# A change to a kernel

A Trainium2 kernel in Tile for eight cores. Each change is traced through the code before it is run; then its result is given, and at the end why.

## The inputs

From the reference program:

~~~python
D_MODEL = 1024
BATCH = 1
SEQ = 2048
DEPTH = 1
GRID_W = 64
CTX_LEN = 256
EPS = 1e-6
MLA_HEADS = 4
MLA_Q_LORA = 256
MLA_KV_LORA = 128
MLA_NOPE = 128
MLA_ROPE = 64
MLA_V = 128
MLA_WIDTH = MLA_HEADS * MLA_V
ROPE_BASE = 10000.0
ATTN_BLOCK = 128
HG_HEADS = 4
HG_K = 128
HG_V = 64
HG_WIDTH = HG_HEADS * HG_V
HG_CHUNK = 64
FN_GROUPS = 4
FN_GROUP_DIM = 64
FN_WIDTH = FN_GROUPS * FN_GROUP_DIM
MIX_WIDTH = MLA_WIDTH + HG_WIDTH + FN_WIDTH
FFN_HIDDEN = -(-8 * D_MODEL // (3 * 256)) * 256
O_CQ = 0
O_CKV = O_CQ + MLA_Q_LORA
O_KR = O_CKV + MLA_KV_LORA
O_HQ = O_KR + MLA_ROPE
O_HFF = O_HQ + HG_HEADS * HG_K
O_HFB = O_HFF + HG_HEADS * HG_K
O_HI = O_HFB + HG_HEADS * HG_K
O_HG = O_HI + HG_WIDTH
O_FN = O_HG + HG_WIDTH
IN_WIDTH = O_FN + FN_WIDTH
kernel_name = 'hybrid_mla_hgrn2_fnet_dit'
_drawn_inputs = setup_float32
def setup_float32(seed: int = 0) -> dict:
    key = jax.random.key(0)
    ks = jax.random.split(key, 20)
    f32 = jnp.float32
    def nrm(k, shape, scale):
        return jax.random.normal(k, shape, f32) * scale
    def gain(k, shape):
        return 1.0 + 0.02 * jax.random.normal(k, shape, f32)
    return {
        'x': nrm(ks[0], (BATCH, SEQ, D_MODEL), 1.0),
        'c': nrm(ks[1], (BATCH, D_MODEL), 1.0),
        'ctx': nrm(ks[2], (BATCH, CTX_LEN, D_MODEL), 1.0),
        'c_ctx': nrm(ks[3], (D_MODEL,), 1.0),
        'w_mod': nrm(ks[4], (DEPTH, D_MODEL, 6 * D_MODEL), D_MODEL ** -0.5),
        'b_mod': nrm(ks[5], (DEPTH, 6 * D_MODEL), 0.02),
        'norm1_g': gain(ks[6], (DEPTH, D_MODEL)),
        'norm2_g': gain(ks[7], (DEPTH, D_MODEL)),
        'w_in': nrm(ks[8], (DEPTH, D_MODEL, IN_WIDTH), D_MODEL ** -0.5),
        'q_norm_g': gain(ks[9], (DEPTH, MLA_Q_LORA)),
        'w_uq': nrm(ks[10], (DEPTH, MLA_Q_LORA, MLA_HEADS * (MLA_NOPE + MLA_ROPE)), MLA_Q_LORA ** -0.5),
        'kv_norm_g': gain(ks[11], (DEPTH, MLA_KV_LORA)),
        'w_ukv': nrm(ks[12], (DEPTH, MLA_KV_LORA, MLA_HEADS * (MLA_NOPE + MLA_V)), MLA_KV_LORA ** -0.5),
        'lb_param': nrm(ks[13], (DEPTH, 2, HG_HEADS * HG_K), 1.0),
        'hg_norm_g': gain(ks[14], (DEPTH, HG_WIDTH)),
        'w_fourier': nrm(ks[15], (DEPTH, FN_WIDTH, FN_WIDTH), FN_WIDTH ** -0.5),
        'w_out': nrm(ks[16], (DEPTH, MIX_WIDTH, D_MODEL), MIX_WIDTH ** -0.5),
        'w_gate_up': nrm(ks[17], (DEPTH, D_MODEL, 2 * FFN_HIDDEN), D_MODEL ** -0.5),
        'w_down': nrm(ks[18], (DEPTH, FFN_HIDDEN, D_MODEL), FFN_HIDDEN ** -0.5),
        'final_norm_g': gain(ks[19], (D_MODEL,)),
    }
def setup_float32(seed=0):
    import zlib
    import numpy as np
    out = dict(_drawn_inputs(seed))
    spreads = {}
    factors = {'ctx': 8.0,
     'norm1_g': 7.032,
     'norm2_g': 13.646,
     'q_norm_g': 24.172,
     'kv_norm_g': 27.106,
     'hg_norm_g': 21.642,
     'final_norm_g': 22.835}
    for name, (base, spread) in spreads.items():
        noise = np.random.default_rng([zlib.crc32(name.encode()), seed]).standard_normal(out[name].shape)
        drawn = base * np.exp(spread * noise) if base else spread * noise
        out[name] = __import__('jax').numpy.asarray(drawn.astype(out[name].dtype))
    for name, factor in factors.items():
        out[name] = (out[name] * factor).astype(out[name].dtype)
    return out
def setup_inputs():
    return {k: jnp.asarray(v).astype(jnp.bfloat16) for k, v in setup_float32(0).items()}
~~~

## The kernel

This version passes the check below. Parts that the changes do not touch are left out, as marked.

~~~python
import math
from contextlib import ExitStack
import numpy as np
import concourse.bass as bass
import concourse.tile as tile
from concourse import mybir
from concourse.kernels.custom_comms.mesh import (
    tile_mesh_allgather_device,
    tile_mesh_alltoall_device,
)
F32 = mybir.dt.float32
F16 = mybir.dt.float16
BF = mybir.dt.bfloat16
ACT = mybir.ActivationFunctionType
ALU = mybir.AluOpType
AX = mybir.AxisListType
GROUPS = [list(range(8))]
ALL8 = ("core_a", "core_b", "hbm")
D = 1024
SEQ = 2048
CTX = 256
T = SEQ // 8
TC = CTX // 8
TT = T + TC
EPS = 1e-6
SCALE = 1.0 / math.sqrt(192.0)
FFN = 2816
HROW = 736
KROW = 2 * TT + 260
def input_shard_spec():
    return {
        "x": (None, ALL8, None),
        "ctx": (None, ALL8, None),
    }
def _rope_tables():
    rows = SEQ // 64
    row_pos = np.repeat(np.arange(rows, dtype=np.float32), 64)
    col_pos = np.tile(np.arange(64, dtype=np.float32), rows)
    inv = (10000.0 ** (-np.arange(0, 32, 2, dtype=np.float32) / 32.0)).astype(np.float32)
    ar = row_pos[:, None] * inv
    ac = col_pos[:, None] * inv
    ang = np.concatenate([ar, ar, ac, ac], axis=-1).astype(np.float64)
    sgn = np.tile(np.repeat(np.array([-1.0, 1.0]), 16), 2)
    t = np.stack([np.tile(np.cos(ang), (1, 4)), np.tile(np.sin(ang) * sgn, (1, 4))], 1)
    t = t.reshape(8, 2, 128, 2, 256).transpose(0, 2, 1, 3, 4)
    return np.ascontiguousarray(t.reshape(8 * 128, 2, 2, 256)).astype(np.float32)
def _dft_tables():
    k = np.arange(SEQ)
    ph = (np.outer(k, k) % SEQ) * (2.0 * np.pi / SEQ)
    c, s = np.cos(ph), np.sin(ph)
    out = np.zeros((8, 128, 16, 512), np.float16)
    for r in range(8):
        cc = c[:, r * T:(r + 1) * T].reshape(16, 128, T)
        ss = s[:, r * T:(r + 1) * T].reshape(16, 128, T)
        out[r, :, :, :T] = cc.transpose(1, 0, 2)
        out[r, :, :, T:] = ss.transpose(1, 0, 2)
    return out.reshape(8 * 128, 16, 512)
def _dft64():
    k = np.arange(64)
    ph = (np.outer(k, k) % 64) * (2.0 * np.pi / 64)
    sc = 1.0 / math.sqrt(SEQ * 64.0)
    c, s = np.cos(ph) * sc, -np.sin(ph) * sc
    out = np.zeros((128, 2, 128), np.float32)
    for g in range(2):
        sl = slice(g * 64, (g + 1) * 64)
        out[sl, 0, sl] = c
        out[sl, 1, sl] = s
    return out.astype(np.float16)
def _hg_masks():
    m = np.zeros((128, 9, 64), np.float32)
    tt = np.arange(128)
    for l in range(7):
        L = 1 << l
# ... lines 74 to 80 left out
    return m
def _dir_table():
    o = np.zeros((8 * 128, 2), np.float32)
    for u in range(8):
        o[u * 128:(u + 1) * 128, 0] = 1.0 if u < 4 else 0.0
        o[u * 128:(u + 1) * 128, 1] = 0.0 if u < 4 else 1.0
    return o
def _misc():
    o = np.zeros((128, 4, 128), np.float32)
    o[:, 0, :] = np.eye(128)
    o[:, 1, :] = np.eye(128)[::-1]
    for g in range(2):
        o[g * 64:(g + 1) * 64, 2, g * 64:(g + 1) * 64] = 1.0
    o[0:32, 3, 0:32] = np.eye(32)[::-1]
    return o
def kernel(tc: tile.TileContext, ins: dict, outs: list) -> None:
    nc = tc.nc
    V, S, P, PE = nc.vector, nc.scalar, nc.gpsimd, nc.tensor
    out = outs[0]
    pid = nc.sync.partition_id()
    import ml_dtypes
    c_rope = nc.inline_tensor(_rope_tables(), name="c_rope")
    c_dft = nc.inline_tensor(_dft_tables(), name="c_dft")
    c_d64 = nc.inline_tensor(_dft64(), name="c_d64")
# ... lines 105 to 110 left out
    with es:
        pers = es.enter_context(tc.sbuf_pool(name="pers", bufs=1))
        ring = es.enter_context(tc.sbuf_pool(name="ring", bufs=6))
        psum = es.enter_context(tc.psum_pool(name="psum", bufs=1))
        NB = {"b": 3, "h": 3, "a": 2}
        def bank(dtype=F32, cols=512, shape=None, tag="b"):
            shape = shape or [128, cols]
            return psum.tile(shape, dtype, tag=tag, name=tag, bufs=NB[tag])
        def wtile(shape):
            return ring.tile(shape, BF, tag="w", name="w")
        ld = nc.sync.dma_start
        esA = ExitStack()
        pA = esA.enter_context(tc.sbuf_pool(name="pA", bufs=1))
        esA1 = ExitStack()
        p1 = esA1.enter_context(tc.sbuf_pool(name="p1", bufs=1))
        crow = pers.tile([16, 128], BF, name="crow")
        ld(out=crow[0:8, :], in_=ins["c"][0, :].rearrange("(k p) -> k p", p=128))
        S.dma_start(out=crow[8:16, :], in_=ins["c_ctx"][:].rearrange("(k p) -> k p", p=128))
        xt = pers.tile([128, 2, D], BF, name="xt")
        for c in range(2):
            ld(out=xt[:, c, :], in_=ins["x"][0, c * 128:(c + 1) * 128, :])
        idh = pers.tile([128, 128], F16, name="idh")
        S.dma_start(out=idh[:], in_=c_f16[:, 0, :])
        wm1 = p1.tile([128, 8, 256], BF, name="wm1")
        ld(out=wm1[:], in_=ins["w_mod"][0, :, bass.ds(pid * 256, 256)].rearrange("(k p) n -> p k n", p=128))
        xc = p1.tile([TC, D], BF, name="xc")
        S.dma_start(out=xc[:], in_=ins["ctx"][0])
        bmod = p1.tile([2, 768], BF, name="bmod")
        ld(out=bmod[:, 0:256], in_=ins["b_mod"][0:1, bass.ds(pid * 256, 256)].to_broadcast([2, 256]))
        grow = p1.tile([18, 128], BF, name="grow")
        S.dma_start(out=grow[0:8, :], in_=ins["norm1_g"][0, :].rearrange("(k p) -> k p", p=128))
        idb = pers.tile([128, 4, 128], BF, name="idb")
        S.dma_start(out=idb[:], in_=c_b16[:])
        S.dma_start(out=grow[8:16, :], in_=ins["norm2_g"][0, :].rearrange("(k p) -> k p", p=128))
        S.dma_start(out=grow[16:18, :], in_=ins["hg_norm_g"][0, :].rearrange("(k p) -> k p", p=128))
        W = ins["w_in"][0].rearrange("(k p) n -> p k n", p=128)
        def load_win(a, b):
            w = wtile([128, 8, b - a])
            ld(out=w[:], in_=W[:, :, a:b])
            return w
        w0 = load_win(0, 448)
        gqr = p1.tile([128, 384], BF, name="gqr")
        ld(out=gqr[:, 0:256], in_=ins["q_norm_g"][0:1, :].to_broadcast([128, 256]))
        ld(out=gqr[:, 256:384], in_=ins["kv_norm_g"][0:1, :].to_broadcast([128, 128]))
        rope = p1.tile([128, 2, 2, 256], F32, name="rope")
        ld(out=rope[:], in_=c_rope[bass.ds(pid * 128, 128)])
        w4 = load_win(2496, 2752)
        w1 = load_win(448, 960)
        w2 = load_win(960, 1472)
        w3 = load_win(1472, 1984)
        w5 = load_win(1984, 2496)
        wuq = p1.tile([128, 2, 768], BF, name="wuq")
        ld(out=wuq[:], in_=ins["w_uq"][0].rearrange("(k p) n -> p k n", p=128))
        wukv = pA.tile([128, 4, 2, 128], BF, name="wukv")
        ld(out=wukv[:].rearrange("p a b c -> p (a b c)"), in_=ins["w_ukv"][0])
        wm2 = wtile([128, 8, 512])
        ld(out=wm2[:], in_=ins["w_mod"][0, :, bass.ds(pid * 512 + 2048, 512)].rearrange("(k p) n -> p k n", p=128))
        ld(out=bmod[:, 256:768], in_=ins["b_mod"][0:1, bass.ds(pid * 512 + 2048, 512)].to_broadcast([2, 512]))
        eps = pers.tile([128, 1], F32, name="eps")
        V.memset(eps[:], EPS)
        onesr = pers.tile([1, 128], F16, name="onesr")
        V.memset(onesr[:], 1.0)
        ident16 = idh[:]
        identb, blk64b = idb[:, 0, :], idb[:, 2, :]
        catT = pers.tile([128, 8, T], BF, name="catT")
        xn = pers.tile([128, 2, D], F32, name="xn")
        g12 = pers.tile([128, 2, D], F16, name="g12")
        I32 = mybir.dt.int32
        def rsqrt(pool, x, n, name):
            hx = pool.tile([128, n], F32, name=name + "h")
            y = pool.tile([128, n], F32, name=name + "y")
            t = pool.tile([128, n], F32, name=name + "t")
            V.tensor_scalar(x, x, EPS, None, op0=ALU.add)
            V.tensor_scalar(y[:].bitcast(I32), x.bitcast(I32), -0.5, 1597463007.0, op0=ALU.mult, op1=ALU.add)
            V.tensor_scalar(hx[:], x, -0.5, None, op0=ALU.mult)
            for _ in range(3):
                V.tensor_mul(t[:], y[:], y[:])
                V.tensor_mul(t[:], t[:], hx[:])
                V.scalar_tensor_tensor(y[:], t[:], 1.5, y[:], op0=ALU.add, op1=ALU.mult)
            return y
        cact = pers.tile([16, 128], F16, name="cact")
        S.activation(cact[:], crow[:], ACT.Silu)
        pc = bank(F16, shape=[128, 16], tag="h")
        PE.transpose(pc[:], cact[:], ident16[0:16, 0:16])
        cT = pers.tile([128, 2, 8], F16, name="cT")
        V.tensor_copy(cT[:].rearrange("p a b -> p (a b)"), pc[:])
        def mod_rows(w, n, o, name):
            pm = bank(F32, shape=[2, n], tag="h")
            for k in range(8):
                PE.matmul(pm[:], cT[:, :, k], w[:, k, :], start=(k == 0), stop=(k == 7))
            m = p1.tile([2, n], F16, name=name)
            V.tensor_add(m[:], pm[:], bmod[:, o:o + n])
            ma = p1.tile([2, 8, n], F16, name=name + "a")
            tile_mesh_allgather_device(tc, ma[:], m[:], "R p f -> S p R f", replica_groups=GROUPS)
            return ma
        mod1 = mod_rows(wm1, 256, 0, "mod1")
        ss = p1.tile([128, 3], F32, name="ss")
        V.memset(ss[:], 1.0)
        sqj = p1.tile([128, D], BF, name="sqj")
        xh = p1.tile([128, 3, D], F16, name="xh")
        for c in range(2):
            S.activation(sqj[:], xt[:, c, :], ACT.Square, scale=1.0 / 32.0, accum_out=ss[:, c:c + 1])
        S.activation(sqj[0:TC, :], xc[:], ACT.Square, scale=1.0 / 32.0, accum_out=ss[0:TC, 2:3])
        rx = rsqrt(p1, ss[:], 3, "rx")
# ... lines 215 to 228 left out
        gcol = pers.tile([128, 18], F32, name="gcol")
# ... lines 230 to 233 left out
        mcol = pers.tile([128, 16, 2], F32, name="mcol")
        V.tensor_copy(mcol[:], pmod[:])
        A1 = pers.tile([128, 8, 2], F32, name="A1")
        V.scalar_tensor_tensor(A1[:], mcol[:, 8:16, :], 1.0, gcol[:, 0:8].unsqueeze(2).to_broadcast([128, 8, 2]), op0=ALU.add, op1=ALU.mult)
        hT = p1.tile([128, 8, TT], F16, name="hT")
        for k in range(8):
# ... lines 240 to 243 left out
            else:
                S.activation(hT[:, k, 0:T], src[:, 0:T], ACT.Identity, scale=A1[:, k, 0:1], bias=mcol[:, k, 0:1])
                S.activation(hT[:, k, T:TT], src[:, T:TT], ACT.Identity, scale=A1[:, k, 1:2], bias=mcol[:, k, 1:2])
        def proj(w, c0, n=TT, m=128):
            pp = bank(F32, shape=[128, TT])
            for k in range(8):
                PE.matmul(pp[0:m, 0:n], w[:, k, c0:c0 + m], hT[:, k, 0:n], start=(k == 0), stop=(k == 7))
            return pp
        kvs = p1.tile([128, KROW], F16, name="kvs")
# ... lines 253 to 256 left out
        st = p1.tile([128, 5], F32, name="st")
        V.memset(st[:], 1.0)
        krt = p1.tile([128, 3, 64], F16, name="krt")
        krx = p1.tile([128, 2, 2, 64], F32, name="krx")
        cqn = p1.tile([128, 2, 256], F16, name="cqn")
        kvx = p1.tile([TC, 128], F16, name="kvx")
        sq1 = p1.tile([128, 256], BF, name="sq1")
# ... lines 264 to 294 left out
        kva = pA.tile([128, 8, KROW], F16, name="kva")
# ... lines 296 to 302 left out
        cq = p1.tile([128, 2, T], F16, name="cq")
        S.copy(cq[:], pt[:])
        zs = p1.tile([128, 2, 256], BF, name="zs")
        for c in range(2):
            pz = bank(F32, shape=[128, 256])
            for k in range(8):
                PE.matmul(pz[:], hT[:, k, c * 128:(c + 1) * 128], w4[:, k, :], start=(k == 0), stop=(k == 7))
            S.copy(zs[:, c, :], pz[:])
        za = pA.tile([128, 8, 512], BF, name="za")
        tile_mesh_allgather_device(tc, za[:], zs[:].rearrange("p c f -> p (c f)"), "R p f -> S p R f", replica_groups=GROUPS)
        qaT = [pA.tile([128, 512], F16, name=f"qaT{i}") for i in range(2)]
        qpe = [pA.tile([128, 512], F16, name=f"qpe{i}") for i in range(2)]
        hgs = p1.tile([128, 8, HROW], BF, name="hgs")
        P.memset(hgs[:, :, 640:HROW], 0.0)
        def rev(ap, n):
            return ap.rearrange("p (c t) -> p c t", c=n)[:, :, ::-1]
        for h in range(4):
            pp = proj(w1, h * 128, n=T)
# ... lines 321 to 344 left out
        hr = pA.tile([128, 8, HROW], BF, name="hr")
        tile_mesh_alltoall_device(tc, hr[:], hgs[:], replica_groups=GROUPS)
        zg = pA.tile([128, 2, T], BF, name="zg")
# ... lines 348 to 350 left out
        wkT = p1.tile([128, 4, 128], BF, name="wkT")
# ... lines 352 to 355 left out
        qpt = p1.tile([128, 2, 256], F16, name="qpt")
        qx = p1.tile([128, 2, 2, 256], F32, name="qx")
# ... lines 358 to 367 left out
        for hp in range(2):
# ... lines 369 to 379 left out
            qn = p1.tile([128, 512], F16, name="qn", bufs=2)
            S.copy(qn[:], pn[:])
            pa = bank()
            for hh in range(2):
                h = 2 * hp + hh
                PE.matmul(pa[:, hh * T:(hh + 1) * T], wkT[:, h, :], qn[:, hh * T:(hh + 1) * T], start=True, stop=True)
            S.copy(qaT[hp][:], pa[:])
        mod2 = mod_rows(wm2, 512, 256, "mod2")
        pmod = bank(F32, shape=[128, 16, 2], tag="a")
        for b in range(16):
            PE.matmul(pmod[:, b, :], mod2[:, 2 + b // 4, (b % 4) * 128:(b % 4 + 1) * 128], ident16[0:2, 0:2], start=True, stop=True)
        mcol2 = pers.tile([128, 16], F32, name="mcol2")
        V.tensor_copy(mcol2[:], pmod[:, :, 0])
        A2 = pers.tile([128, 8], F32, name="A2")
        V.scalar_tensor_tensor(A2[:], mcol2[:, 8:16], 1.0, gcol[:, 8:16], op0=ALU.add, op1=ALU.mult)
        for gi in range(2):
            for hf in range(2):
                pgb = bank(tag="a")
                PE.matmul(pgb[:], onesr[:], mod2[0:1, gi * 6 + hf, :], start=True, stop=True)
                S.copy(g12[:, gi, hf * 512:(hf + 1) * 512], pgb[:])
        esA1.close()
        dft = []
        for i in range(2):
            w = ring.tile([128, 8, 512], F16, tag="w", name="w")
            ld(out=w[:], in_=c_dft[bass.ds(pid * 128, 128), i * 8:(i + 1) * 8, :])
            dft.append(w)
        d64 = pA.tile([128, 2, 128], F16, name="d64")
        ld(out=d64[:], in_=c_d64[:])
        wfr = pA.tile([128, 2, 256], BF, name="wfr")
        ld(out=wfr[:], in_=ins["w_fourier"][0].rearrange("(k p) n -> p k n", p=128))
        mixT = pA.tile([128, 2, T], BF, name="mixT")
        for j in range(2):
            pf = bank()
            for tb in range(16):
                PE.matmul(pf[:], za[:, tb // 2, (tb % 2) * 256 + j * 128:(tb % 2) * 256 + (j + 1) * 128], dft[tb // 8][:, tb % 8, :], start=(tb == 0), stop=(tb == 15))
            ab = pA.tile([128, 512], BF, name="ab", bufs=2)
            V.tensor_copy(ab[:], pf[:])
            px = bank(F32, shape=[128, T])
            for i in range(2):
                PE.matmul(px[:], d64[:, i, :], ab[:, i * T:(i + 1) * T], start=(i == 0), stop=(i == 1))
            V.tensor_copy(mixT[:, j, :], px[:])
        for j in range(2):
            px = bank(F32, shape=[128, T])
            for i in range(2):
                PE.matmul(px[:], wfr[:, i, j * 128:(j + 1) * 128], mixT[:, i, :], start=(i == 0), stop=(i == 1))
            V.tensor_copy(catT[:, 6 + j, :], px[:])
        esA2 = ExitStack()
        p2 = esA2.enter_context(tc.sbuf_pool(name="p2", bufs=1, reuse_waits="tile"))
        msk = p2.tile([128, 9, 64], F32, name="msk")
        ld(out=msk[:], in_=c_mask[:])
        dirv = p2.tile([128, 2], F32, name="dirv")
        ld(out=dirv[:], in_=c_dir[bass.ds(pid * 128, 128), :])
        Aq = p2.tile([128, 16, 128], BF, name="Aq")
        oin = p2.tile([64, 16, 128], BF, name="oin")
        Uo = p2.tile([128, 24, 64], F32, name="Uo")
        Ut = p2.tile([128, 16, 64], F32, name="Ut")
        Dc = p2.tile([128, 24], F32, name="Dc")
        Dt = p2.tile([128, 24], F32, name="Dt")
        Sa = p2.tile([128, 17, 64], F32, name="Sa")
        Sb = p2.tile([128, 16, 64], BF, name="Sb")
        md, mr = dirv[:, 0:1], dirv[:, 1:2]
        def level(ap, L, half):
            return ap.rearrange("p (b two l) -> p b two l", two=2, l=L)[:, :, half, :]
        def gates(z, n, shape):
            th = p2.tile([128, 512], F32, name="th", bufs=1)
            thv = th[:, 0:n].rearrange("p (a b) -> p a b", a=shape)
            S.activation(thv, z, ACT.Tanh, scale=0.5)
            Ft = p2.tile([128, 512], F32, name="Ft", bufs=2)
            P.tensor_scalar(Ft[:, 0:n], th[:, 0:n], 0.5, 0.5, op0=ALU.mult, op1=ALU.add)
            Bk = p2.tile([128, 512], BF, name="Bk", bufs=2)
            P.tensor_scalar(Bk[:, 0:n], th[:, 0:n], -0.5, 0.5, op0=ALU.mult, op1=ALU.add)
            return Ft, Bk
        def tree(prev, n, l):
            nt = p2.tile([128, n // 2], F32, name=f"T{l}", bufs=2)
            pv_ = prev.rearrange("p (a two) -> p a two", two=2)
            P.tensor_mul(nt[:], pv_[:, :, 0], pv_[:, :, 1])
            return nt
# ... lines 457 to 459 left out
        for l in range(5):
            L = 1 << l
# ... lines 462 to 466 left out
        pb = bank(BF, shape=[32, 8, 128], tag="h")
        for c in range(8):
            PE.transpose(pb[:, c, :], Bk[:, c * 32:(c + 1) * 32], identb)
        BTc = p2.tile([32, 8, 128], BF, name="BTc")
# ... lines 471 to 476 left out
        for g in range(4):
# ... lines 478 to 483 left out
            Pd = p2.tile([128, 4, 2, 64], BF, name="Pd", bufs=2)
# ... lines 485 to 487 left out
            Pl = p2.tile([128, 7, 4, 64], BF, name="Pl", bufs=2)
# ... lines 489 to 491 left out
            for l in range(7):
                L = 1 << l
# ... lines 494 to 512 left out
            for c in range(4):
                vi = hr[:, 2 * g + c // 2, 512 + (c % 2) * 64:576 + (c % 2) * 64]
                PE.matmul(po[:, c, :], vi, Pd[:, c].rearrange("p b t -> p (b t)"), start=True, stop=False, skip_group_check=True)
                for l in range(7):
                    L = 1 << l
                    PE.matmul(level(po[:, c, :], L, 1), vi, Pl[:, l, c, :].rearrange("p (b l) -> p b l", l=L), start=False, stop=(l == 6), skip_group_check=True)
            S.copy(oin[:, 4 * g:4 * g + 4, :], po[:])
            pb = bank(BF, shape=[128, 4, 128], tag="h")
            for c in range(4):
                PE.transpose(pb[:, c, :], Bk[:, c * 128:(c + 1) * 128], identb)
            BT = p2.tile([128, 4, 128], BF, name="BT", bufs=2)
            V.tensor_copy(BT[:], pb[:])
            pu = bank(F32, shape=[128, 4, 64], tag="h")
            for c in range(4):
                vi = hr[:, 2 * g + c // 2, 512 + (c % 2) * 64:576 + (c % 2) * 64]
                PE.matmul(pu[:, c, :], BT[:, c, :], vi, start=True, stop=True)
            S.copy(Ut[:, 4 * g:4 * g + 4, :], pu[:])
        Ux = p2.tile([128, 16, 64], F32, name="Ux")
        P.tensor_scalar(Ux[:], Ut[:, ::-1, :], mr, None, op0=ALU.mult)
        V.scalar_tensor_tensor(Uo[:, 8:24, :].rearrange("p a b -> p (a b)"), Ut[:].rearrange("p a b -> p (a b)"), md, Ux[:].rearrange("p a b -> p (a b)"), op0=ALU.mult, op1=ALU.add)
        Dx = p2.tile([128, 24], F32, name="Dx")
        for a, b in ((0, 8), (8, 24)):
            V.tensor_scalar(Dx[:, a:b], Dt[:, a:b][:, ::-1], mr, None, op0=ALU.mult)
            V.scalar_tensor_tensor(Dc[:, a:b], Dt[:, a:b], md, Dx[:, a:b], op0=ALU.mult, op1=ALU.add)
        Sc = p2.tile([128, 8, 64], F32, name="Sc")
        V.tensor_copy(Sc[:, 0, :], Uo[:, 0, :])
        for j in range(1, 8):
            dst = Sc[:, j, :] if j < 7 else Sa[:, 0, :]
            V.scalar_tensor_tensor(dst, Sc[:, j - 1, :], Dc[:, j:j + 1], Uo[:, j, :], op0=ALU.mult, op1=ALU.add)
        for j in range(15):
            V.scalar_tensor_tensor(Sa[:, j + 1, :], Sa[:, j, :], Dc[:, 8 + j:9 + j], Uo[:, 8 + j, :], op0=ALU.mult, op1=ALU.add)
        P.tensor_scalar(Ux[:], Sa[:, 0:16, :][:, ::-1, :], mr, None, op0=ALU.mult)
        V.scalar_tensor_tensor(Sb[:].rearrange("p a b -> p (a b)"), Sa[:, 0:16, :].rearrange("p a b -> p (a b)"), md, Ux[:].rearrange("p a b -> p (a b)"), op0=ALU.mult, op1=ALU.add)
        osd = p2.tile([64, 8, T], BF, name="osd")
        for g in range(4):
            po = bank(F32, shape=[64, 4, 128], tag="h")
            for c in range(4):
                PE.matmul(po[:, c, :], Sb[:, 4 * g + c, :], Aq[:, 4 * g + c, :], start=True, stop=True)
            V.tensor_add(osd[:, 2 * g:2 * g + 2, :].rearrange("p a b -> p (a b)"), po[:].rearrange("p a b -> p (a b)"), oin[:, 4 * g:4 * g + 4, :].rearrange("p a b -> p (a b)"))
        orc = p2.tile([64, 8, T], BF, name="orc")
        tile_mesh_alltoall_device(tc, orc[:], osd[:], replica_groups=GROUPS)
        vctx = p2.tile([128, 2, 130], F16, name="vctx")
        P.memset(vctx[:, :, 128:130], 1.0)
        kctx = p2.tile([128, 2, 256], F16, name="kctx")
# ... lines 557 to 561 left out
        V.tensor_copy(vctx[:, :, 0:128], pvx[:])
        def keyblk(kb):
            if kb < 16:
                R, c = kb // 2, kb % 2
                return (kva[:, R, c * 128:(c + 1) * 128], kva[:, R, TT + c * 128:TT + (c + 1) * 128],
                        kva[:, R, 2 * TT + c * 130:2 * TT + c * 130 + 129])
            i = kb - 16
            return (kctx[:, 0, i * 128:(i + 1) * 128], kctx[:, 1, i * 128:(i + 1) * 128], vctx[:, i, 0:129])
        olT = p2.tile([128, 1024], BF, name="olT")
        mzs = []
        for hf in range(2):
            mz = p2.tile([128, 4, 128], F16, name=f"mz{hf}")
            P.memset(mz[:], 0.0)
            mzs.append(mz)
        for hf in range(2):
            mx = p2.tile([128, 4, 5], F32, name="mx", bufs=2)
            for qb in range(4):
                qs = slice(qb * 128, (qb + 1) * 128)
                for s in range(5):
                    ps = bank()
                    if s < 4:
                        r1, r2, nn = kva[:, 2 * s:2 * s + 2, 0:T], kva[:, 2 * s:2 * s + 2, TT:TT + T], 512
                    else:
                        r1, r2, nn = kctx[:, 0, :], kctx[:, 1, :], 256
                    PE.matmul(ps[:, 0:nn], qaT[hf][:, qs], r1, start=True, stop=False)
                    PE.matmul(ps[:, 0:nn], qpe[hf][:, qs], r2, start=False, stop=True)
                    V.tensor_reduce(mx[:, qb, s:s + 1], ps[:, 0:nn], axis=AX.X, op=ALU.max)
            m1 = p2.tile([128, 4], F32, name="m1", bufs=2)
            V.tensor_reduce(m1[:], mx[:], axis=AX.X, op=ALU.max)
            V.tensor_scalar(mzs[hf][:, :, 64], m1[:], -1.0 / 16.0, None, op0=ALU.mult)
            pmx = bank()
            for qb in range(4):
                PE.matmul(pmx[:, qb * 128:(qb + 1) * 128], mzs[hf][:, qb, :], ident16, start=True, stop=True)
            V.tensor_copy(qpe[hf][64:65, :], pmx[64:65, :])
            pacc = [bank(F32, shape=[128, 2, 129], tag="a") for _ in range(2)]
            for kb in range(18):
# ... lines 598 to 601 left out
                Et = p2.tile([128, 512], BF, name="Et", bufs=6)
# ... lines 603 to 605 left out
            for i in range(2):
                rs = p2.tile([128, 2, 1], F32, name="rs", bufs=2)
                V.reciprocal(rs[:], pacc[i][:, :, 128:129])
                ol = p2.tile([128, 2, 128], BF, name="ol", bufs=2)
# ... lines 610 to 620 left out
        o4 = p2.tile([128, 2, T], F32, name="o4")
# ... lines 622 to 626 left out
        sq4 = p2.tile([128, 2, T], BF, name="sq4")
# ... lines 628 to 630 left out
        rr = p2.tile([128, 2, T], F32, name="rr")
        S.activation(rr[:].rearrange("p a b -> p (a b)"), pr[:], ACT.Ln, scale=1.0 / 64.0, bias=eps[:])
        S.activation(rr[:], rr[:], ACT.Exp, scale=-0.5)
        for j in range(2):
            V.scalar_tensor_tensor(rr[:, j, :], rr[:, j, :], gcol[:, 16 + j:17 + j], zg[:, j, :], op0=ALU.mult, op1=ALU.mult)
        V.tensor_mul(catT[:, 4:6, :], o4[:], rr[:])
        wo = []
        for i in range(2):
            w = wtile([128, 8, 512])
            ld(out=w[:], in_=ins["w_out"][0, :, i * 512:(i + 1) * 512].rearrange("(k p) n -> p k n", p=128))
            wo.append(w)
        order = [6, 7, 4, 5, 0, 1, 2, 3]
        for c in range(2):
            for i in range(2):
                py = bank()
                for n_, k in enumerate(order):
                    PE.matmul(py[:], catT[:, k, c * 128:(c + 1) * 128], wo[i][:, k, :], start=(n_ == 0), stop=(n_ == 7))
                sl = slice(i * 512, (i + 1) * 512)
                V.tensor_mul(xn[:, c, sl], py[:], g12[:, 0, sl])
# ... lines 650 to 652 left out
        esB = ExitStack()
        pB = esB.enter_context(tc.sbuf_pool(name="pB", bufs=1, reuse_waits="tile"))
        fng = pB.tile([128, D], BF, name="fng")
        ld(out=fng[:], in_=ins["final_norm_g"][:].unsqueeze(0).to_broadcast([128, D]))
        h2T = pB.tile([128, 8, T], F16, name="h2T")
        s2 = pB.tile([128, 2], F32, name="s2")
        xh2 = pB.tile([128, 2, D], F16, name="xh2")
        sq2 = pB.tile([128, D], BF, name="sq2")
# ... lines 661 to 664 left out
        for k2 in range(4):
            pt = bank(F16, shape=[128, 2, T])
            for kk in range(2):
# ... lines 668 to 670 left out
                if kk == 0:
                    V.tensor_scalar(h2T[:, k, :], pt[:, kk, :], A2[:, k:k + 1], mcol2[:, k:k + 1], op0=ALU.mult, op1=ALU.add)
                else:
                    S.activation(h2T[:, k, :], pt[:, kk, :], ACT.Identity, scale=A2[:, k:k + 1], bias=mcol2[:, k:k + 1])
        Wg = ins["w_gate_up"][0].rearrange("(k p) n -> p k n", p=128)
        Wd = ins["w_down"][0].rearrange("(k p) n -> p k n", p=128)
        pd = [bank(tag="a"), bank(tag="a"), bank(tag="h"), bank(tag="h")]
        actT = pB.tile([128, 22, T], BF, name="actT")
        wd = pB.tile([128, 22, D], BF, name="wd")
        LATE = 10
        def down(c, hb):
            for i in range(2):
                PE.matmul(pd[2 * c + i][:], actT[:, hb, c * 128:(c + 1) * 128], wd[:, hb, i * 512:(i + 1) * 512], start=(hb == 0), stop=(hb == 21))
        for q in range(11):
            w = wtile([128, 8, 2, 256])
            ld(out=w[:, :, 0, :], in_=Wg[:, :, q * 256:(q + 1) * 256])
            ld(out=w[:, :, 1, :], in_=Wg[:, :, FFN + q * 256:FFN + (q + 1) * 256])
            if q % 2 == 0:
                nb = min(4, 22 - 2 * q)
                ld(out=wd[:, 2 * q:2 * q + nb, :], in_=Wd[:, 2 * q:2 * q + nb, :])
            for b in range(2):
                hb = 2 * q + b
# ... lines 693 to 696 left out
                sg = pB.tile([128, T], BF, name="sg", bufs=3)
# ... lines 698 to 702 left out
        s3 = pB.tile([128, 2, 2], F32, name="s3")
        sm = pB.tile([128, 2], F32, name="sm")
        og = out[0].rearrange("(r c p) d -> p c r d", r=8, c=2)
        for c in range(2):
# ... lines 707 to 709 left out
            xg = pB.tile([128, D], F32, name="xg", bufs=2)
            t2 = pB.tile([128, D], F32, name="t2", bufs=2)
# ... lines 712 to 719 left out
            fo = pB.tile([128, D], BF, name="fo", bufs=2)
            S.activation(fo[:, 0:512], xg[:, 0:512], ACT.Copy, scale=r3[:])
            V.tensor_scalar(fo[:, 512:1024], xg[:, 512:1024], r3[:], None, op0=ALU.mult)
            rec = pB.tile([128, 8, D], BF, name=f"rec{c}")
# ... lines 724 to 728 left out
~~~

## The check

Each version is built for the chip and then run in the instruction-level simulator with its race detector on. The run must end, and the outputs must be finite and agree with the reference within bounds. A version can fail by a data race, a semaphore race, a deadlock, NaN or inf, wrong values, a read of memory that it has not written, or a refusal by the build. The simulator fills memory that was never written with NaN and refuses most reads of bytes that still belong to an earlier tile. Tile gives a tile its slot at its first write; tiles of one tag take their slots in the order in which the code first writes them, while other ready work may be reordered; a deadlock over slots is found when the kernel is built.

## Change 1, to the kernel above

~~~diff
--- before.py
+++ after.py
@@ -123,20 +123,24 @@
         pA = esA.enter_context(tc.sbuf_pool(name="pA", bufs=1))
         esA1 = ExitStack()
         p1 = esA1.enter_context(tc.sbuf_pool(name="p1", bufs=1))
+        eps = pers.tile([128, 1], F32, name="eps")
+        V.memset(eps[:], EPS)
+        warm = pers.tile([128, 1], F32, name="warm")
+        S.activation(warm[:], eps[:], ACT.Silu)
         crow = pers.tile([16, 128], BF, name="crow")
         ld(out=crow[0:8, :], in_=ins["c"][0, :].rearrange("(k p) -> k p", p=128))
-        S.dma_start(out=crow[8:16, :], in_=ins["c_ctx"][:].rearrange("(k p) -> k p", p=128))
-        xt = pers.tile([128, 2, D], BF, name="xt")
-        for c in range(2):
-            ld(out=xt[:, c, :], in_=ins["x"][0, c * 128:(c + 1) * 128, :])
+        ld(out=crow[8:16, :], in_=ins["c_ctx"][:].rearrange("(k p) -> k p", p=128))
         idh = pers.tile([128, 128], F16, name="idh")
         S.dma_start(out=idh[:], in_=c_f16[:, 0, :])
+        xt = pers.tile([128, 2, D], BF, name="xt")
+        ld(out=xt[:, 0, :], in_=ins["x"][0, 0:128, :])
+        xc = p1.tile([TC, D], BF, name="xc")
+        S.dma_start(out=xc[:], in_=ins["ctx"][0])
         wm1 = p1.tile([128, 8, 256], BF, name="wm1")
         ld(out=wm1[:], in_=ins["w_mod"][0, :, bass.ds(pid * 256, 256)].rearrange("(k p) n -> p k n", p=128))
-        xc = p1.tile([TC, D], BF, name="xc")
-        S.dma_start(out=xc[:], in_=ins["ctx"][0])
-        bmod = p1.tile([2, 768], BF, name="bmod")
-        ld(out=bmod[:, 0:256], in_=ins["b_mod"][0:1, bass.ds(pid * 256, 256)].to_broadcast([2, 256]))
+        ld(out=xt[:, 1, :], in_=ins["x"][0, 128:256, :])
+        bmod = p1.tile([2, 256], BF, name="bmod")
+        ld(out=bmod[:], in_=ins["b_mod"][0:1, bass.ds(pid * 256, 256)].to_broadcast([2, 256]))
         grow = p1.tile([18, 128], BF, name="grow")
         S.dma_start(out=grow[0:8, :], in_=ins["norm1_g"][0, :].rearrange("(k p) -> k p", p=128))
         idb = pers.tile([128, 4, 128], BF, name="idb")
@@ -144,8 +148,10 @@
         S.dma_start(out=grow[8:16, :], in_=ins["norm2_g"][0, :].rearrange("(k p) -> k p", p=128))
         S.dma_start(out=grow[16:18, :], in_=ins["hg_norm_g"][0, :].rearrange("(k p) -> k p", p=128))
         W = ins["w_in"][0].rearrange("(k p) n -> p k n", p=128)
-        def load_win(a, b):
+        def load_win(a, b, gate=None):
             w = wtile([128, 8, b - a])
+            if gate is not None:
+                V.tensor_copy(w[0:1, 0, 0:1], gate)
             ld(out=w[:], in_=W[:, :, a:b])
             return w
         w0 = load_win(0, 448)
@@ -154,20 +160,6 @@
         ld(out=gqr[:, 256:384], in_=ins["kv_norm_g"][0:1, :].to_broadcast([128, 128]))
         rope = p1.tile([128, 2, 2, 256], F32, name="rope")
         ld(out=rope[:], in_=c_rope[bass.ds(pid * 128, 128)])
-        w4 = load_win(2496, 2752)
-        w1 = load_win(448, 960)
-        w2 = load_win(960, 1472)
-        w3 = load_win(1472, 1984)
-        w5 = load_win(1984, 2496)
-        wuq = p1.tile([128, 2, 768], BF, name="wuq")
-        ld(out=wuq[:], in_=ins["w_uq"][0].rearrange("(k p) n -> p k n", p=128))
-        wukv = pA.tile([128, 4, 2, 128], BF, name="wukv")
-        ld(out=wukv[:].rearrange("p a b c -> p (a b c)"), in_=ins["w_ukv"][0])
-        wm2 = wtile([128, 8, 512])
-        ld(out=wm2[:], in_=ins["w_mod"][0, :, bass.ds(pid * 512 + 2048, 512)].rearrange("(k p) n -> p k n", p=128))
-        ld(out=bmod[:, 256:768], in_=ins["b_mod"][0:1, bass.ds(pid * 512 + 2048, 512)].to_broadcast([2, 512]))
-        eps = pers.tile([128, 1], F32, name="eps")
-        V.memset(eps[:], EPS)
         onesr = pers.tile([1, 128], F16, name="onesr")
         V.memset(onesr[:], 1.0)
         ident16 = idh[:]
@@ -175,18 +167,12 @@
         catT = pers.tile([128, 8, T], BF, name="catT")
         xn = pers.tile([128, 2, D], F32, name="xn")
         g12 = pers.tile([128, 2, D], F16, name="g12")
-        I32 = mybir.dt.int32
+        mhalf = pers.tile([128, 8], F32, name="mhalf")
+        V.memset(mhalf[:], -0.5)
         def rsqrt(pool, x, n, name):
-            hx = pool.tile([128, n], F32, name=name + "h")
-            y = pool.tile([128, n], F32, name=name + "y")
-            t = pool.tile([128, n], F32, name=name + "t")
-            V.tensor_scalar(x, x, EPS, None, op0=ALU.add)
-            V.tensor_scalar(y[:].bitcast(I32), x.bitcast(I32), -0.5, 1597463007.0, op0=ALU.mult, op1=ALU.add)
-            V.tensor_scalar(hx[:], x, -0.5, None, op0=ALU.mult)
-            for _ in range(3):
-                V.tensor_mul(t[:], y[:], y[:])
-                V.tensor_mul(t[:], t[:], hx[:])
-                V.scalar_tensor_tensor(y[:], t[:], 1.5, y[:], op0=ALU.add, op1=ALU.mult)
+            y = pool.tile([128, n], F32, name=name)
+            P.tensor_scalar(y[:], x, EPS, None, op0=ALU.add)
+            P.tensor_tensor(out=y[:], in0=y[:], in1=mhalf[:, 0:n], op=ALU.pow)
             return y
         cact = pers.tile([16, 128], F16, name="cact")
         S.activation(cact[:], crow[:], ACT.Silu)
@@ -194,16 +180,27 @@
         PE.transpose(pc[:], cact[:], ident16[0:16, 0:16])
         cT = pers.tile([128, 2, 8], F16, name="cT")
         V.tensor_copy(cT[:].rearrange("p a b -> p (a b)"), pc[:])
-        def mod_rows(w, n, o, name):
+        def mod_rows(w, n, b, m, ma):
             pm = bank(F32, shape=[2, n], tag="h")
             for k in range(8):
                 PE.matmul(pm[:], cT[:, :, k], w[:, k, :], start=(k == 0), stop=(k == 7))
-            m = p1.tile([2, n], F16, name=name)
-            V.tensor_add(m[:], pm[:], bmod[:, o:o + n])
-            ma = p1.tile([2, 8, n], F16, name=name + "a")
-            tile_mesh_allgather_device(tc, ma[:], m[:], "R p f -> S p R f", replica_groups=GROUPS)
-            return ma
-        mod1 = mod_rows(wm1, 256, 0, "mod1")
+            V.tensor_add(m, pm[:], b)
+            tile_mesh_allgather_device(tc, ma, m, "R p f -> S p R f", replica_groups=GROUPS)
+        modr = p1.tile([2, 256], F16, name="modr")
+        mod1 = p1.tile([2, 8, 256], F16, name="mod1")
+        mod_rows(wm1, 256, bmod[:], modr[:], mod1[:])
+        mg = modr[0:1, 0:1]
+        w4 = load_win(2496, 2752, mg)
+        w1 = load_win(448, 960, mg)
+        w2 = load_win(960, 1472, mg)
+        w3 = load_win(1472, 1984, mg)
+        w5 = load_win(1984, 2496, mg)
+        wuq = p1.tile([128, 2, 768], BF, name="wuq")
+        V.tensor_copy(wuq[0:1, 0, 0:1], mg)
+        ld(out=wuq[:], in_=ins["w_uq"][0].rearrange("(k p) n -> p k n", p=128))
+        wukv = pA.tile([128, 4, 2, 128], BF, name="wukv")
+        V.tensor_copy(wukv[0:1, 0, 0, 0:1], mg)
+        ld(out=wukv[:].rearrange("p a b c -> p (a b c)"), in_=ins["w_ukv"][0])
         ss = p1.tile([128, 3], F32, name="ss")
         V.memset(ss[:], 1.0)
         sqj = p1.tile([128, D], BF, name="sqj")
@@ -310,6 +307,15 @@
             S.copy(zs[:, c, :], pz[:])
         za = pA.tile([128, 8, 512], BF, name="za")
         tile_mesh_allgather_device(tc, za[:], zs[:].rearrange("p c f -> p (c f)"), "R p f -> S p R f", replica_groups=GROUPS)
+        dft = []
+        for i in range(2):
+            w = ring.tile([128, 8, 512], F16, tag="w", name="w")
+            ld(out=w[:], in_=c_dft[bass.ds(pid * 128, 128), i * 8:(i + 1) * 8, :])
+            dft.append(w)
+        d64 = pA.tile([128, 2, 128], F16, name="d64")
+        ld(out=d64[:], in_=c_d64[:])
+        wfr = pA.tile([128, 2, 256], BF, name="wfr")
+        ld(out=wfr[:], in_=ins["w_fourier"][0].rearrange("(k p) n -> p k n", p=128))
         qaT = [pA.tile([128, 512], F16, name=f"qaT{i}") for i in range(2)]
         qpe = [pA.tile([128, 512], F16, name=f"qpe{i}") for i in range(2)]
         hgs = p1.tile([128, 8, HROW], BF, name="hgs")
@@ -384,7 +390,34 @@
                 h = 2 * hp + hh
                 PE.matmul(pa[:, hh * T:(hh + 1) * T], wkT[:, h, :], qn[:, hh * T:(hh + 1) * T], start=True, stop=True)
             S.copy(qaT[hp][:], pa[:])
-        mod2 = mod_rows(wm2, 512, 256, "mod2")
+        esA1.close()
+        mixT = pA.tile([128, 2, T], BF, name="mixT")
+        for j in range(2):
+            pf = bank()
+            for tb in range(16):
+                PE.matmul(pf[:], za[:, tb // 2, (tb % 2) * 256 + j * 128:(tb % 2) * 256 + (j + 1) * 128], dft[tb // 8][:, tb % 8, :], start=(tb == 0), stop=(tb == 15))
+            ab = pA.tile([128, 512], BF, name="ab", bufs=2)
+            S.copy(ab[:], pf[:])
+            px = bank(F32, shape=[128, T])
+            for i in range(2):
+                PE.matmul(px[:], d64[:, i, :], ab[:, i * T:(i + 1) * T], start=(i == 0), stop=(i == 1))
+            S.copy(mixT[:, j, :], px[:])
+        for j in range(2):
+            px = bank(F32, shape=[128, T])
+            for i in range(2):
+                PE.matmul(px[:], wfr[:, i, j * 128:(j + 1) * 128], mixT[:, i, :], start=(i == 0), stop=(i == 1))
+            V.tensor_copy(catT[:, 6 + j, :], px[:])
+        hg1 = hr[0:1, 0, 0:1]
+        def gated(w):
+            V.tensor_copy(w[0:1].rearrange("p a b -> p (a b)")[:, 0:1], hg1)
+        wm2 = wtile([128, 8, 512])
+        gated(wm2)
+        ld(out=wm2[:], in_=ins["w_mod"][0, :, bass.ds(pid * 512 + 2048, 512)].rearrange("(k p) n -> p k n", p=128))
+        bmod2 = pA.tile([2, 512], BF, name="bmod2")
+        ld(out=bmod2[:], in_=ins["b_mod"][0:1, bass.ds(pid * 512 + 2048, 512)].to_broadcast([2, 512]))
+        mod2r = pA.tile([2, 512], F16, name="mod2r")
+        mod2 = ring.tile([2, 8, 512], F16, tag="w", name="w")
+        mod_rows(wm2, 512, bmod2[:], mod2r[:], mod2[:])
         pmod = bank(F32, shape=[128, 16, 2], tag="a")
         for b in range(16):
             PE.matmul(pmod[:, b, :], mod2[:, 2 + b // 4, (b % 4) * 128:(b % 4 + 1) * 128], ident16[0:2, 0:2], start=True, stop=True)
@@ -397,32 +430,21 @@
                 pgb = bank(tag="a")
                 PE.matmul(pgb[:], onesr[:], mod2[0:1, gi * 6 + hf, :], start=True, stop=True)
                 S.copy(g12[:, gi, hf * 512:(hf + 1) * 512], pgb[:])
-        esA1.close()
-        dft = []
+        wo = []
         for i in range(2):
-            w = ring.tile([128, 8, 512], F16, tag="w", name="w")
-            ld(out=w[:], in_=c_dft[bass.ds(pid * 128, 128), i * 8:(i + 1) * 8, :])
-            dft.append(w)
-        d64 = pA.tile([128, 2, 128], F16, name="d64")
-        ld(out=d64[:], in_=c_d64[:])
-        wfr = pA.tile([128, 2, 256], BF, name="wfr")
-        ld(out=wfr[:], in_=ins["w_fourier"][0].rearrange("(k p) n -> p k n", p=128))
-        mixT = pA.tile([128, 2, T], BF, name="mixT")
-        for j in range(2):
-            pf = bank()
-            for tb in range(16):
-                PE.matmul(pf[:], za[:, tb // 2, (tb % 2) * 256 + j * 128:(tb % 2) * 256 + (j + 1) * 128], dft[tb // 8][:, tb % 8, :], start=(tb == 0), stop=(tb == 15))
-            ab = pA.tile([128, 512], BF, name="ab", bufs=2)
-            V.tensor_copy(ab[:], pf[:])
-            px = bank(F32, shape=[128, T])
-            for i in range(2):
-                PE.matmul(px[:], d64[:, i, :], ab[:, i * T:(i + 1) * T], start=(i == 0), stop=(i == 1))
-            V.tensor_copy(mixT[:, j, :], px[:])
-        for j in range(2):
-            px = bank(F32, shape=[128, T])
-            for i in range(2):
-                PE.matmul(px[:], wfr[:, i, j * 128:(j + 1) * 128], mixT[:, i, :], start=(i == 0), stop=(i == 1))
-            V.tensor_copy(catT[:, 6 + j, :], px[:])
+            w = wtile([128, 8, 512])
+            gated(w)
+            ld(out=w[:], in_=ins["w_out"][0, :, i * 512:(i + 1) * 512].rearrange("(k p) n -> p k n", p=128))
+            wo.append(w)
+        Wg = ins["w_gate_up"][0].rearrange("(k p) n -> p k n", p=128)
+        def load_gu(q, early):
+            w = wtile([128, 8, 2, 256])
+            if early:
+                V.tensor_copy(w[0:1, 0, 0, 0:1], hg1)
+            ld(out=w[:, :, 0, :], in_=Wg[:, :, q * 256:(q + 1) * 256])
+            ld(out=w[:, :, 1, :], in_=Wg[:, :, FFN + q * 256:FFN + (q + 1) * 256])
+            return w
+        gul = [load_gu(q, True) for q in range(4)]
         esA2 = ExitStack()
         p2 = esA2.enter_context(tc.sbuf_pool(name="p2", bufs=1, reuse_waits="tile"))
         msk = p2.tile([128, 9, 64], F32, name="msk")
@@ -435,7 +457,6 @@
         Ut = p2.tile([128, 16, 64], F32, name="Ut")
         Dc = p2.tile([128, 24], F32, name="Dc")
         Dt = p2.tile([128, 24], F32, name="Dt")
-        Sa = p2.tile([128, 17, 64], F32, name="Sa")
         Sb = p2.tile([128, 16, 64], BF, name="Sb")
         md, mr = dirv[:, 0:1], dirv[:, 1:2]
         def level(ap, L, half):
@@ -521,34 +542,32 @@
             for c in range(4):
                 PE.transpose(pb[:, c, :], Bk[:, c * 128:(c + 1) * 128], identb)
             BT = p2.tile([128, 4, 128], BF, name="BT", bufs=2)
-            V.tensor_copy(BT[:], pb[:])
+            S.copy(BT[:], pb[:])
             pu = bank(F32, shape=[128, 4, 64], tag="h")
             for c in range(4):
                 vi = hr[:, 2 * g + c // 2, 512 + (c % 2) * 64:576 + (c % 2) * 64]
                 PE.matmul(pu[:, c, :], BT[:, c, :], vi, start=True, stop=True)
             S.copy(Ut[:, 4 * g:4 * g + 4, :], pu[:])
         Ux = p2.tile([128, 16, 64], F32, name="Ux")
-        P.tensor_scalar(Ux[:], Ut[:, ::-1, :], mr, None, op0=ALU.mult)
+        S.activation(Ux[:], Ut[:, ::-1, :], ACT.Copy, scale=mr)
         V.scalar_tensor_tensor(Uo[:, 8:24, :].rearrange("p a b -> p (a b)"), Ut[:].rearrange("p a b -> p (a b)"), md, Ux[:].rearrange("p a b -> p (a b)"), op0=ALU.mult, op1=ALU.add)
         Dx = p2.tile([128, 24], F32, name="Dx")
         for a, b in ((0, 8), (8, 24)):
             V.tensor_scalar(Dx[:, a:b], Dt[:, a:b][:, ::-1], mr, None, op0=ALU.mult)
             V.scalar_tensor_tensor(Dc[:, a:b], Dt[:, a:b], md, Dx[:, a:b], op0=ALU.mult, op1=ALU.add)
-        Sc = p2.tile([128, 8, 64], F32, name="Sc")
-        V.tensor_copy(Sc[:, 0, :], Uo[:, 0, :])
-        for j in range(1, 8):
-            dst = Sc[:, j, :] if j < 7 else Sa[:, 0, :]
-            V.scalar_tensor_tensor(dst, Sc[:, j - 1, :], Dc[:, j:j + 1], Uo[:, j, :], op0=ALU.mult, op1=ALU.add)
-        for j in range(15):
-            V.scalar_tensor_tensor(Sa[:, j + 1, :], Sa[:, j, :], Dc[:, 8 + j:9 + j], Uo[:, 8 + j, :], op0=ALU.mult, op1=ALU.add)
-        P.tensor_scalar(Ux[:], Sa[:, 0:16, :][:, ::-1, :], mr, None, op0=ALU.mult)
-        V.scalar_tensor_tensor(Sb[:].rearrange("p a b -> p (a b)"), Sa[:, 0:16, :].rearrange("p a b -> p (a b)"), md, Ux[:].rearrange("p a b -> p (a b)"), op0=ALU.mult, op1=ALU.add)
+        Sa = p2.tile([128, 24, 64], F32, name="Sa")
+        V.tensor_copy(Sa[:, 0, :], Uo[:, 0, :])
+        for j in range(1, 23):
+            V.scalar_tensor_tensor(Sa[:, j, :], Sa[:, j - 1, :], Dc[:, j:j + 1], Uo[:, j, :], op0=ALU.mult, op1=ALU.add)
+        S.activation(Ux[:], Sa[:, 7:23, :][:, ::-1, :], ACT.Copy, scale=mr)
+        V.scalar_tensor_tensor(Sb[:].rearrange("p a b -> p (a b)"), Sa[:, 7:23, :].rearrange("p a b -> p (a b)"), md, Ux[:].rearrange("p a b -> p (a b)"), op0=ALU.mult, op1=ALU.add)
         osd = p2.tile([64, 8, T], BF, name="osd")
         for g in range(4):
             po = bank(F32, shape=[64, 4, 128], tag="h")
+            PE.matmul(po[:], identb[0:64, 0:64], oin[:, 4 * g:4 * g + 4, :], start=True, stop=False, skip_group_check=True)
             for c in range(4):
-                PE.matmul(po[:, c, :], Sb[:, 4 * g + c, :], Aq[:, 4 * g + c, :], start=True, stop=True)
-            V.tensor_add(osd[:, 2 * g:2 * g + 2, :].rearrange("p a b -> p (a b)"), po[:].rearrange("p a b -> p (a b)"), oin[:, 4 * g:4 * g + 4, :].rearrange("p a b -> p (a b)"))
+                PE.matmul(po[:, c, :], Sb[:, 4 * g + c, :], Aq[:, 4 * g + c, :], start=False, stop=True, skip_group_check=True)
+            (S.copy if g % 2 else V.tensor_copy)(osd[:, 2 * g:2 * g + 2, :].rearrange("p a b -> p (a b)"), po[:].rearrange("p a b -> p (a b)"))
         orc = p2.tile([64, 8, T], BF, name="orc")
         tile_mesh_alltoall_device(tc, orc[:], osd[:], replica_groups=GROUPS)
         vctx = p2.tile([128, 2, 130], F16, name="vctx")
@@ -574,9 +593,10 @@
             P.memset(mz[:], 0.0)
             mzs.append(mz)
         for hf in range(2):
-            mx = p2.tile([128, 4, 5], F32, name="mx", bufs=2)
+            mx = p2.tile([128, 4, 1152], BF, name="mx", bufs=1)
             for qb in range(4):
                 qs = slice(qb * 128, (qb + 1) * 128)
+                sc = p2.tile([128, 2304], BF, name="sc", bufs=2)
                 for s in range(5):
                     ps = bank()
                     if s < 4:
@@ -585,9 +605,12 @@
                         r1, r2, nn = kctx[:, 0, :], kctx[:, 1, :], 256
                     PE.matmul(ps[:, 0:nn], qaT[hf][:, qs], r1, start=True, stop=False)
                     PE.matmul(ps[:, 0:nn], qpe[hf][:, qs], r2, start=False, stop=True)
-                    V.tensor_reduce(mx[:, qb, s:s + 1], ps[:, 0:nn], axis=AX.X, op=ALU.max)
+                    S.copy(sc[:, s * 512:s * 512 + nn], ps[:, 0:nn])
+                V.tensor_max(mx[:, qb, :], sc[:, 0:1152], sc[:, 1152:2304])
+            for w_ in (576, 288, 144, 72):
+                V.tensor_max(mx[:, :, 0:w_], mx[:, :, 0:w_], mx[:, :, w_:2 * w_])
             m1 = p2.tile([128, 4], F32, name="m1", bufs=2)
-            V.tensor_reduce(m1[:], mx[:], axis=AX.X, op=ALU.max)
+            V.tensor_reduce(m1[:], mx[:, :, 0:72], axis=AX.X, op=ALU.max)
             V.tensor_scalar(mzs[hf][:, :, 64], m1[:], -1.0 / 16.0, None, op0=ALU.mult)
             pmx = bank()
             for qb in range(4):
@@ -634,11 +657,6 @@
         for j in range(2):
             V.scalar_tensor_tensor(rr[:, j, :], rr[:, j, :], gcol[:, 16 + j:17 + j], zg[:, j, :], op0=ALU.mult, op1=ALU.mult)
         V.tensor_mul(catT[:, 4:6, :], o4[:], rr[:])
-        wo = []
-        for i in range(2):
-            w = wtile([128, 8, 512])
-            ld(out=w[:], in_=ins["w_out"][0, :, i * 512:(i + 1) * 512].rearrange("(k p) n -> p k n", p=128))
-            wo.append(w)
         order = [6, 7, 4, 5, 0, 1, 2, 3]
         for c in range(2):
             for i in range(2):
@@ -672,7 +690,6 @@
                     V.tensor_scalar(h2T[:, k, :], pt[:, kk, :], A2[:, k:k + 1], mcol2[:, k:k + 1], op0=ALU.mult, op1=ALU.add)
                 else:
                     S.activation(h2T[:, k, :], pt[:, kk, :], ACT.Identity, scale=A2[:, k:k + 1], bias=mcol2[:, k:k + 1])
-        Wg = ins["w_gate_up"][0].rearrange("(k p) n -> p k n", p=128)
         Wd = ins["w_down"][0].rearrange("(k p) n -> p k n", p=128)
         pd = [bank(tag="a"), bank(tag="a"), bank(tag="h"), bank(tag="h")]
         actT = pB.tile([128, 22, T], BF, name="actT")
@@ -682,9 +699,7 @@
             for i in range(2):
                 PE.matmul(pd[2 * c + i][:], actT[:, hb, c * 128:(c + 1) * 128], wd[:, hb, i * 512:(i + 1) * 512], start=(hb == 0), stop=(hb == 21))
         for q in range(11):
-            w = wtile([128, 8, 2, 256])
-            ld(out=w[:, :, 0, :], in_=Wg[:, :, q * 256:(q + 1) * 256])
-            ld(out=w[:, :, 1, :], in_=Wg[:, :, FFN + q * 256:FFN + (q + 1) * 256])
+            w = gul[q] if q < 4 else load_gu(q, False)
             if q % 2 == 0:
                 nb = min(4, 22 - 2 * q)
                 ld(out=wd[:, 2 * q:2 * q + nb, :], in_=Wd[:, 2 * q:2 * q + nb, :])
~~~

### Trace

1. The diff, in order.
 - `eps` moves up and `warm` is added. The loads of `crow`, `xt`, `xc` and `wm1` are reordered, and `bmod` shrinks to [2, 256].
 - `load_win` gains a gate write. `w4` to `w5`, `wuq` and `wukv` move behind `mod_rows`.
 - `rsqrt` becomes two GpSimd instructions using `mhalf`.
 - `dft`, `d64` and `wfr` load earlier. `esA1.close()` and the Fourier block move up.
 - `wm2`, `mod2`, `wo` and four gate-up tiles now take ring slots before p2 opens.
 - `Sc` and `Sa` merge into a [128, 24, 64] `Sa`. Some copies move to ScalarE, and `oin` is added through the PE.
 - Score maxima go through `sc` [128, 2304] (two buffers) and `mx` [128, 4, 1152] (one buffer), both BF.

2. Start. `V.memset(eps[:], EPS)` precedes `S.activation(warm[:], eps[:], ACT.Silu)`, so the source is written. Both halves of `crow` and of `xt` are still loaded. `bmod` columns 0 to 255 are loaded and only those are read.

3. Do the gates expose garbage? `V.tensor_copy(w[0:1, 0, 0:1], gate)` writes one element, and the following DMA overwrites the whole tile. Tile orders the write-after-write. `mg` is `modr`, written by `V.tensor_add(m, pm[:], b)` before the first gated load is traced. `hg1` is `hr[0:1, 0, 0:1]`, filled by the all-to-all. Neither gate waits on a later instruction.

4. `rsqrt`. The printed statistics have 3, 5 and 2 columns, within the 8 of `mhalf`. `x` is SBUF for the printed `ss[:]`, and GpSimd may read SBUF. The second instruction is in place over the same partitions, so no Q7 core reads another's share. The old code changed `x` in place; any later read of `x` would lie in left-out lines. The Trainium skill does not say whether `pow` is offered on GpSimd.

5. Ring tag `w`, six slots, order of first writes: w0, w4, w1, w2, w3, w5, dft0, dft1, wm2, mod2, wo0, wo1, gul0 to gul3, then q = 4 to 10. Could a slot wait on something later?
 - dft0 takes w0's slot, and dft1 takes w4's, whose last reads are the `pz` matmuls above.
 - wm2, mod2, wo0 and wo1 take w1, w2, w3 and w5, all projections traced before.
 - gul0 and gul1 take the dft slots, whose Fourier matmuls come earlier. gul2 takes wm2's slot, and gul3 takes mod2's after the `pgb` matmuls.
 - q = 4 and 5 take the `wo` slots, read by the `py` matmuls before the FFN. q = 6 takes gul0, read at q = 0, and q = 10 takes q = 4's slot.

 Every release depends only on earlier work, so no cycle appears. Every tile is at most 8192 bytes per partition; `mod2` is 8·512·2 = 8192.

6. `mod2` receives peers' data in a reused slot. Tile traces the collective with its ready signals; the helper's body is not printed, so its handshake cannot be followed here. No printed line shows an unordered access.

7. After `esA1.close()`, which p1 tile is still read? The Fourier block uses `za`, `d64`, `wfr`, `mixT` and `ab` in pA and `dft` in the ring. `mod_rows` uses `cT` in pers plus `bmod2` and `mod2r` in pA. None is in p1.

8. Recurrence. Old `Sc` 0 to 6 become new `Sa` 0 to 6; old `Sa[0]` is new 7; old `Sa[j + 1]` is new 8 + j, so j = 14 gives 22. The old 0:16 is therefore 7:23, exactly what is read. Index 23 is never written and never read. `ACT.Copy` with a [128, 1] scale is a legal pointer operand, and a reversed view is only a negative step along the free dimension.

9. `po`. The identity matmul covers [64, 512] fp32, one bank, with `start=True`. The four following writes have `start=False`. By the Trainium skill's PSUM page the first clears the bank's bits and sets its columns', so the others add. Contraction is 64 rows on both operands. `oin` is fully written by the four `S.copy` trips.

10. Maxima. s = 0 fills 0:512, s = 2 fills 1024:1536, s = 4 fills 2048:2304, so all 2304 columns exist. Halves of 1152 fold to 576, 288, 144 and 72, and `mx[:, :, 0:72]` holds the maximum. The in-place output coincides exactly with in0. BF rounding moves only the softmax shift, which numerator and denominator share.

11. Space while p2 is open, bytes per partition.
 - pers: crow 256, xt 4096, idh 256, idb 1024, eps and warm 64, onesr 256, catT 4096, xn 8192, g12 4096, mhalf 32, cact 256, the small rest 416. Sum 23040.
 - ring: 6·8192 = 49152.
 - pA: wukv 2048, kva 8·836·2 = 13376, za 8192, qaT and qpe 4096, hr 11776, zg 1024, d64 512, wfr 1024, mixT 1024, ab 2048, bmod2 and mod2r 2048. Sum 47168.
 - p2: msk 2304, dirv 32, Aq 4096, oin 4096, Uo 6144, Ut 4096, Dc and Dt 192, Sb 2048, th 2048, Ft 4096, Bk 2048, BTc 2048, Pd 2048, Pl 7168, BT 2048, Ux 4096, Dx 96, Sa 6144, osd 4096, orc 4096, vctx 544, kctx 1024, olT 2048, mz 2048, mx 9216, sc 9216, m1 and rs 128, Et 6144, ol 1024, o4 2048, sq4 1024, rr 2048. Sum 99552, without the `T{l}` tiles.

 Total 218912. The Trainium skill's SBUF page gives 224 KiB active and about 208 KiB, 212992 bytes, after the descriptor scratch. The printed tiles exceed that by 5920 bytes, before any tree tile.

12. Does the same count refuse the passing kernel? Remove 18432 for the new `mx` and `sc` and add 192 for the old `mx`. Remove 2048 for `bmod2` and `mod2r` and 64 for `warm` and `mhalf`, and add 256 for the larger old `Sc` plus `Sa`. That gives 198816, and about 4096 of trees makes 202912, which fits with some 10 KiB left. So the count agrees with the passing code, and the growth of about 20 KiB crosses the line. pA cannot be gone by then: `kva`, `hr`, `qaT` and `zg` are read inside p2's life.

13. Weighing. Ring order, recurrence, PSUM accumulation and maxima close. Left uncertain are `pow` on GpSimd and whether the builder holds back the 16 KiB scratch; at a full 224 KiB the total would fit. Space is settled at build on every schedule, so a refusal for lack of SBUF is the likeliest first failure.

Verdict before the run: the build refuses it (chance of passing: 38 in 100).

### Result

The version was refused by the build.

~~~text
ValueError: Not enough space for pool "p2" with 101.21875 kb per partition, max_allocated=0 in MemoryType.SB. There was 91.28125 kb per partition left
Pool allocated at kernel.py:517
~~~

## Trying a fix

Steps 11 to 13 found it. Their 99552 bytes plus 4096 of trees are the message's 101.21875 kb for "p2"; 91.28125 kb, 93472 bytes, remain, so 10176 bytes must go. The growth is `mx` and `sc`, 18432 bytes; folding before `mx` shrinks `mx`, and one buffer instead of two shrinks `sc`, where it arose.

~~~diff
--- before.py
+++ after.py
@@ -594,8 +594,8 @@
             mzs.append(mz)
         for hf in range(2):
-            mx = p2.tile([128, 4, 1152], BF, name="mx", bufs=1)
+            mx = p2.tile([128, 4, 288], BF, name="mx", bufs=1)
             for qb in range(4):
                 qs = slice(qb * 128, (qb + 1) * 128)
-                sc = p2.tile([128, 2304], BF, name="sc", bufs=2)
+                sc = p2.tile([128, 2304], BF, name="sc", bufs=1)
                 for s in range(5):
                     ps = bank()
@@ -607,6 +607,8 @@
                     PE.matmul(ps[:, 0:nn], qpe[hf][:, qs], r2, start=False, stop=True)
                     S.copy(sc[:, s * 512:s * 512 + nn], ps[:, 0:nn])
-                V.tensor_max(mx[:, qb, :], sc[:, 0:1152], sc[:, 1152:2304])
-            for w_ in (576, 288, 144, 72):
+                for w_ in (1152, 576):
+                    V.tensor_max(sc[:, 0:w_], sc[:, 0:w_], sc[:, w_:2 * w_])
+                V.tensor_max(mx[:, qb, :], sc[:, 0:288], sc[:, 288:576])
+            for w_ in (144, 72):
                 V.tensor_max(mx[:, :, 0:w_], mx[:, :, 0:w_], mx[:, :, w_:2 * w_])
             m1 = p2.tile([128, 4], F32, name="m1", bufs=2)
~~~

`mx` falls from 9216 to 2304 bytes and `sc` from 9216 to 4608, so p2 needs 92128 of 93472 bytes and 1344 stay free. The folds cover all 2304 columns in exact halves, the two within `sc` in place. With one buffer, the next `sc` waits only for earlier folds, so no cycle arises. What remains is a fault hidden by the refusal: `pow` on GpSimd, or the gather into the ring slot of `mod2`. Chance of passing: 70 in 100.

The patched version passed the check.

The run confirms that with `mx` at 2304 bytes and `sc` at 4608 the pools fit and the outputs agree with the reference within bounds; the patched version was not run on a chip. The patch cures the fault for the check. It gives up the second `sc` buffer, so one block's score copies cannot overlap the previous block's folds. The two hunks ran only together. "The growth is `mx` and `sc`" is loose: `bmod2`, `mod2r`, `warm` and `mhalf` add 2112.

## Why change 1 failed

The deciding rule: a pool that opens needs room for all of its buffers at once, beside the pools still open. It follows from the message's comparison of the whole of "p2" with what is left. Before the change, p2 took 85664 of 95584 bytes, by subtraction from the message's figures. That left 9920 bytes to spare, and only two padded `mx` buffers of 192 bytes in all held the maxima. The change's growth of 17984 in p2 and 2112 outside it exceeds that margin.

On a chip. The build refuses this version, so no program exists and nothing reaches a chip.

The trace in hindsight. The verdict was right. Steps 11 and 12 decided it: the p2 sum of 99552 plus "about 4096 of trees" is exactly what the message asks for.

The outer sum, 119360, would leave 93632 of 212992, and the message leaves 93472. The 160 bytes between them are not in the printed tiles, and their source is not shown.

The 4096 for the `T{l}` tiles rested on left-out lines and proved right. The result settles step 13's doubt about the limit: a full 224 KiB was not available. The doubt about `pow` on GpSimd is answered by the patched version, which keeps that line. Step 6's handshake stays unprinted, but the patched version keeps that too.

To carry over. When a change adds or enlarges SBUF tiles, in a pool or in those open beside it, add up in bytes every buffer of the pool and of the pools still open. Set the total against the roughly 208 KiB that the Trainium skill's SBUF page gives as usable, not 224 KiB.
